# A change to a kernel

A Trainium2 kernel in Tile. Each change is traced through the code before it is run; then its result is given, and at the end why.

## The inputs

From the reference program:

~~~python
D_MODEL = 1024
BATCH = 1
SEQ = 256
DEPTH = 2
CHUNK = 64
Q_BLOCK = 128
EPS = 1e-6
MAX_OFFSET = 4096
HG_HEADS = 4
HG_DK = 128
HG_DV = 128
HG_WIDTH = HG_HEADS * HG_DV
MLA_HEADS = 8
MLA_NOPE = 64
MLA_ROPE = 32
MLA_V = 64
MLA_Q_LORA = 384
MLA_KV_LORA = 256
MLA_DQK = MLA_NOPE + MLA_ROPE
MLA_WIDTH = MLA_HEADS * MLA_V
ROPE_BASE = 10000.0
N_EXPERTS = 16
N_GROUPS = 4
EXPERTS_PER_GROUP = N_EXPERTS // N_GROUPS
TOPK_GROUPS = 1
TOP_K = 2
D_EXPERT = 512
IN_SIZES = (HG_HEADS * HG_DK,
            HG_HEADS * HG_DK,
            HG_HEADS * HG_DV,
            HG_WIDTH,
            MLA_Q_LORA,
            MLA_KV_LORA,
            MLA_ROPE,
            2 * D_MODEL)
IN_COLS = int(sum(IN_SIZES))
IN_SPLITS = tuple(int(v) for v in np.cumsum(IN_SIZES)[:-1])
kernel_name = "hybrid_hgrn2_mla_grouped_moe_adaln"
_drawn_inputs = setup_inputs
def setup_inputs(seed: int = 0) -> dict:
    key = jax.random.key(seed)
    ks = jax.random.split(key, 24)
    f32 = jnp.float32
    D = D_MODEL
    def nrm(k, shape, scale):
        return jax.random.normal(k, shape, f32) * scale
    positions = (jax.random.randint(ks[2], (BATCH, 1), 0, MAX_OFFSET, dtype=jnp.int32)
                 + jnp.arange(SEQ, dtype=jnp.int32)[None, :]).astype(jnp.int32)
    return {
        "x": nrm(ks[0], (BATCH, SEQ, D), 1.0),
        "c": nrm(ks[1], (BATCH, D), 1.0),
        "positions": positions,
        "ada_w": nrm(ks[3], (DEPTH, D, 6 * D), 0.5 * D ** -0.5),
        "ada_b": nrm(ks[4], (DEPTH, 6 * D), 0.02),
        "norm1_g": 1.0 + nrm(ks[5], (DEPTH, D), 0.02),
        "w_in": nrm(ks[6], (DEPTH, D, IN_COLS), D ** -0.5),
        "hg_lb_logits": nrm(ks[7], (DEPTH, HG_HEADS * HG_DK), 1.0),
        "hg_norm_g": 1.0 + nrm(ks[8], (DEPTH, HG_WIDTH), 0.02),
        "q_norm_g": 1.0 + nrm(ks[9], (DEPTH, MLA_Q_LORA), 0.02),
        "w_q_up": nrm(ks[10], (DEPTH, MLA_Q_LORA, MLA_HEADS * MLA_DQK), MLA_Q_LORA ** -0.5),
        "kv_norm_g": 1.0 + nrm(ks[11], (DEPTH, MLA_KV_LORA), 0.02),
        "w_kv_up": nrm(ks[12], (DEPTH, MLA_KV_LORA, MLA_HEADS * (MLA_NOPE + MLA_V)), MLA_KV_LORA ** -0.5),
        "w_br_a": nrm(ks[13], (DEPTH, HG_WIDTH, D), HG_WIDTH ** -0.5),
        "w_br_b": nrm(ks[14], (DEPTH, MLA_WIDTH, D), MLA_WIDTH ** -0.5),
        "w_out": nrm(ks[15], (DEPTH, D, D), D ** -0.5),
        "norm2_g": 1.0 + nrm(ks[16], (DEPTH, D), 0.02),
        "w_router": nrm(ks[17], (D, N_EXPERTS), D ** -0.5),
        "router_bias": nrm(ks[18], (N_EXPERTS,), 0.01),
        "w_gate": nrm(ks[19], (DEPTH, N_EXPERTS, D, D_EXPERT), D ** -0.5),
        "w_up": nrm(ks[20], (DEPTH, N_EXPERTS, D, D_EXPERT), D ** -0.5),
        "w_down": nrm(ks[21], (DEPTH, N_EXPERTS, D_EXPERT, D), D_EXPERT ** -0.5),
        "final_g": 1.0 + nrm(ks[22], (D,), 0.02),
    }
def setup_inputs(seed=0):
    import zlib
    import numpy as np
    out = dict(_drawn_inputs(seed))
    spreads = {}
    factors = {'norm1_g': 4.41,
     'hg_lb_logits': 3.821,
     'hg_norm_g': 3.752,
     'q_norm_g': 4.211,
     'kv_norm_g': 6.71,
     'final_g': 8.104,
     'norm2_g': 2.849}
    for name, (base, spread) in spreads.items():
        noise = np.random.default_rng([zlib.crc32(name.encode()), seed]).standard_normal(out[name].shape)
        drawn = base * np.exp(spread * noise) if base else spread * noise
        out[name] = __import__('jax').numpy.asarray(drawn.astype(out[name].dtype))
    for name, factor in factors.items():
        out[name] = (out[name] * factor).astype(out[name].dtype)
    return out
~~~

## The kernel

This version passes the check below. Parts that the changes do not touch are left out, as marked.

~~~python
from contextlib import ExitStack
import numpy as np
import concourse.bass as bass
import concourse.tile as tile
from concourse import mybir
from concourse._compat import with_exitstack
F32 = mybir.dt.float32
F32R = mybir.dt.float32r
U8 = mybir.dt.uint8
BF16 = mybir.dt.bfloat16
I32 = mybir.dt.int32
AF = mybir.ActivationFunctionType
ALU = mybir.AluOpType
AX = mybir.AxisListType
ENG = mybir.EngineType
P = 128
T = 256
NT = T // P
D = 1024
J = D // P
DEPTH = 2
EPS = 1e-6
HEADS = 4
LEVELS = (1, 2, 4, 8, 16, 32, 64)
MH = 8
NOPE = 64
ROPE = 32
DQK = NOPE + ROPE
MV = 64
QL = 384
KVL = 256
E = 16
NG = 4
CAP = 64
F = 512
FJ = F // P
IN_COLS = 4768
C_Q, C_F, C_V, C_HG, C_CQ, C_KV, C_KR, C_G = 0, 512, 1024, 1536, 2048, 2432, 2688, 2720
N_LAT = QL + KVL + ROPE
NW = 4
SEC = 8192
HALF = SEC // 2
QUART = SEC // 4
QD = D // 4
BIG = 1e30
MAGIC = 12582912.0
INV2PI = 0.15915494309189535
PI2_A, PI2_B, PI2_C = 6.28125, 0.0019350051879882812, 3.019916e-07
PI_F = 3.1415925
_VEC = [("ident", P), ("iota", CAP), ("mb", 1), ("swap", P), ("inv", 1), ("sgn", 1), ("four", 1), ("lt4", 16),
# ... lines 51 to 53 left out
_AT = {}
for _n, _w in _VEC:
    _AT[_n] = (sum(w for m, w in _VEC[:len(_AT)]), _w)
N_VEC = sum(w for _, w in _VEC)
N_MSK = P * (len(LEVELS) + 2)
SECTIONS = ("qf", "vg", "ga", "gb", "br", "out")
def _constants():
# ... lines 61 to 63 left out
    c["iota"] = np.tile(1 + np.arange(CAP), (P, 1))
    c["mb"] = np.where(i[:, None] < 64, -BIG, 0.0)
    c["swap"] = np.eye(P)[i ^ 16]
    half = ROPE // 2
    inv = np.power(10000.0, -np.arange(half) / half).astype(np.float32)
    c["inv"] = inv[i % half][:, None]
    c["sgn"] = np.where(i % ROPE < half, -1.0, 1.0)[:, None]
    c["four"] = np.where(i % 32 == 0, 1.0, 0.0)[:, None]
    k = np.arange(4)
    c["lt4"] = np.tile((k[None, :] < k[:, None]).reshape(1, 16), (P, 1))
    s, t = i[:, None], i[None, :]
    m = [s == t]
    for n in LEVELS:
        m.append((s // (2 * n) == t // (2 * n)) & ((s // n) % 2 == 0) & ((t // n) % 2 == 1))
    m.append(s < t)
    return c, np.concatenate(m, axis=1).astype(np.float32)
def _rows(w, lead=0):
    *a, r, n = w.shape
    k = r // P
    w = w.reshape(*a, k, P, n)
    return np.moveaxis(w, -2, -3)
def _lay_out(v):
    parts, msk = _constants()
    def cols(a):
        a = a.reshape(-1, P)
        return a.T
# ... lines 90 to 98 left out
    def pick(*spans):
        return np.concatenate([w_in[..., a:b] for a, b in spans], axis=-1)
    lat = pick((C_CQ, C_G)).reshape(DEPTH, P, 2, J // 2 * N_LAT).transpose(0, 2, 1, 3)
    br = np.concatenate([_rows(v["w_br_a"]), _rows(v["w_br_b"])], axis=2)
    secs = [pick((C_F, C_F + 512), (C_Q, C_Q + 512)), pick((C_HG, C_HG + 512), (C_V, C_V + 512)), pick((C_G, C_G + D)),
            pick((C_G + D, C_G + 2 * D)), br, _rows(v["w_out"])]
    wb = np.stack([a.reshape(DEPTH, P, J, 2, 512).transpose(0, 3, 1, 2, 4).reshape(DEPTH, 2, P, HALF) for a in secs],
                  axis=1)
    q = _rows(v["w_q_up"]).reshape(DEPTH, P, 3, MH, DQK)
# ... lines 108 to 111 left out
    ada = _rows(w[:1, :, :2 * D]).reshape(P, J, 8, QD)
    ada = np.moveaxis(ada, 2, 0).reshape(2, 4, P, QUART)
    adat = np.moveaxis(w.transpose(0, 2, 1).reshape(DEPTH, 24, 2, P, D), 2, 3).reshape(DEPTH, 6, 4, P, QUART)
    we = np.empty((DEPTH, E // 2, 3, P, SEC), np.float32)
    for i, n in enumerate(("w_gate", "w_up", "w_down")):
        w = _rows(v[n])
        w = w.reshape(DEPTH, E // 2, 2, *w.shape[2:])
        w = w.transpose(0, 1, 3, 4, 2, 5)
        if i == 2:
            w = w.reshape(DEPTH, E // 2, P, FJ, 2, 4, 256).transpose(0, 1, 2, 5, 3, 4, 6)
        we[:, :, i] = w.reshape(DEPTH, E // 2, P, SEC)
    xT = np.moveaxis(v["x"][0].reshape(T, J, P), 0, 2).transpose(1, 0, 2)
    d = {"x": xT, "pos": v["positions"], "vec": vec, "msk": msk, "lat": lat, "wb": wb,
         "wq": wq, "wkv": wkv.reshape(DEPTH, P, -1), "ada": ada,
         "adat": adat, "crow": v["c"], "we": we}
    return {k: np.ascontiguousarray(a) for k, a in d.items()}
def _ap(t, dims):
    return bass.AP(tensor=t.tensor, offset=t.offset, ap=[t.ap[0]] + [list(d) for d in dims])
@with_exitstack
def trunk(ctx: ExitStack, tc: tile.TileContext, x, pos, vec_in, msk_in, lat_in, wb, wq_in, wkv_in, ada_in, adat_in, crow_in, we,
          out, stop=None):
    nc = tc.nc
    pe, ve, ac, gp = nc.tensor, nc.vector, nc.scalar, nc.gpsimd
    one = ctx.enter_context(tc.tile_pool(name="one", bufs=1))
    wk = ctx.enter_context(tc.tile_pool(name="wk", bufs=1))
    ps = ctx.enter_context(tc.tile_pool(name="ps", bufs=8, space=bass.MemoryType.PSUM))
    uid = [0]
    def nm(s):
        uid[0] += 1
        return f"{s}_{uid[0]}"
    def bank():
        return ps.tile([P, 512], F32, tag="bank", name=nm("bank"))
    def t2(name, shape=None, dt=F32):
        return wk.tile(shape or [P, 2, T], dt, tag="t2", bufs=6, name=nm(name))
    def solo(tag, shape, dt=F32):
        return wk.tile(shape, dt, tag=tag, bufs=1, name=nm(tag))
    def mm(o, l, r, start, stop):
        pe.matmul(o, l, r, start=start, stop=stop)
    size = {t: HALF for t in ("A0", "A1", "B0", "B1", "C0", "C1", "x0", "x1")}
    size.update(r0=QUART, r1=QUART, hA=QUART, vm=QUART // 2, attn=QUART // 2)
    free = set(size) - {"vm", "attn", "hA"}
    blocked = {"C0", "C1", "x0", "x1"}
    held = {}
    def load(o, src):
        tc.keep_in_program_order(nc.sync.dma_start(o, src))
    def fetch(key, tag, src, at=0, cuts=1):
        assert tag in free, (key, tag)
        free.discard(tag)
        n = src.shape[-1]
        t = wk.tile([P, size[tag]], F32, tag=tag, bufs=1, name=nm("_".join(map(str, key)) + tag))
        o = t if len(src.shape) == 2 else t.rearrange("p (q n) -> p q n", n=n)
        for c in range(cuts):
            c = slice(c * n // cuts, (c + 1) * n // cuts)
            load(o[..., c], src[..., c])
        held.setdefault(key, []).append((at, t, tag))
    vec = one.tile([P, N_VEC], F32, name="vec")
    nc.sync.dma_start(vec, vec_in)
    def v_(name, i=0, n=None):
        o, w = _AT[name]
        return vec[:, o + i:o + (i + n if n else w)]
    crow = one.tile([P, D], F32, name="crow")
    nc.sync.dma_start(crow, bass.AP(tensor=crow_in.tensor, offset=crow_in.offset, ap=[[0, P], [1, D]]))
    xT = one.tile([P, J, T], F32, name="xT")
    nc.sync.dma_start(xT, x)
    posi = solo("vm", [P, T], I32)
    nc.sync.dma_start(posi, bass.AP(tensor=pos.tensor, offset=pos.offset, ap=[[0, P], [1, T]]))
    msk = one.tile([P, len(LEVELS) + 1, P], U8, name="msk")
    ident, swap = v_("ident"), v_("swap")
    first = {(i, q): wk.tile([P, HALF], F32, tag=t, bufs=1, name=f"first{i}{q}")
             for i, q, t in ((1, 0, "B1"), (0, 0, "B0"), (1, 2, "C0"), (0, 2, "x0"))}
    def first_load(h):
        for q in (h, h + 1):
            for i in (1, 0):
                nc.sync.dma_start(first[i, h][:, (q - h) * QUART:(q - h + 1) * QUART], ada_in[i, q])
    first_load(0)
    ada_at = {0: [(0, 2), (0, 3), (0, 4), (0, 5), (1, 0), (1, 1)], 1: [(1, 2), (1, 3), (1, 4), (1, 5)]}
    todo, atodo, layer = [], [], [-1]
    for l in range(DEPTH):
        todo.append([("sec", l, n, h) for n in ("lat",) + SECTIONS for h in range(2)])
        todo.append([("moe", l, p, i, h) for p in range(E // 2) for i in range(3) for h in range(2)
                     if (p, i, h) != (0, 2, 1)])
    def issue():
        while todo and not todo[0]:
            todo.pop(0)
        for n, part in enumerate(todo[:2]):
            while part:
                key = part[0]
                if key[0] == "sec":
                    tags = ("A0", "A1", "B0") if key[2] in ("lat", "qf") else ("A0", "A1")
                elif key[1] > layer[0] or n and todo[0] and (todo[0][0][0] == "moe" or todo[0][0][2] in ("lat", "qf")):
                    break
                else:
                    tags = ("B0", "B1", "C0", "C1", "x0", "x1") + (() if n and todo[0] else ("A0", "A1"))
                s = [t for t in tags if t in free and t not in blocked]
                if not s:
                    break
                part.pop(0)
                if key[0] == "sec":
                    _, l, name, h = key
                    fetch(key, s[0], lat_in[l, h] if name == "lat" else wb[l, SECTIONS.index(name), h],
                          cuts=4 if key == ("sec", 1, "lat", 0) else 1)
                    if key == ("sec", 0, "lat", 0):
                        first_load(2)
                else:
                    _, l, p, i, h = key
                    fetch(key[:4], s[0], we[l, p, i][:, h * HALF:(h + 1) * HALF], h * HALF,
                          cuts=(1 if p < E // 2 - 1 else 4 if (i, h) in ((1, 1), (2, 1)) else 2))
            if part and part[0][0] == "moe":
                break
        while atodo:
            s = [t for t in ("r0", "r1") if t in free]
            if not s:
                break
            key = atodo.pop(0)
            fetch(key, s[0], adat_in[key[1:]])
    def early(l):
        at = HALF
        for t in ("vm", "attn", "r1"):
            free.add(t)
            fetch(("moe", l, 0, 2), t, we[l, 0, 2][:, at:at + size[t]], at)
            at += size[t]
    def late(l):
        free.add("hA")
        fetch(("moe", l, 1, 1), "hA", we[l, 1, 1][:, HALF:HALF + QUART], HALF)
    def take(*key):
        return held[key][0][1]
    def done(*key):
        free.update(tag for _, _, tag in held.pop(key))
        issue()
    again, used_up = {}, {}
    def spent(l, p, i, j):
        for e in list(held["moe", l, p, i]):
            at, t, tag = e
            n = t.shape[1]
            if not at <= j * 1024 < at + n:
                continue
            if p == 0 and n == HALF:
                if tag not in again:
                    again[tag] = todo[0].pop(0)
                _, a, b, c, h = again[tag]
                q = slice(j * 1024 - at, (j + 1) * 1024 - at)
                if q.start >= QUART or (b, c, h) != (1, 1, 1):
                    load(t[:, q], we[a, b, c][:, h * HALF:(h + 1) * HALF][:, q])
            used_up[tag] = used_up.get(tag, 0) + 1024
            if used_up[tag] == n:
                del used_up[tag]
                held["moe", l, p, i].remove(e)
                if tag in again:
                    _, a, b, c, h = again.pop(tag)
                    o = QUART if (b, c, h) == (1, 1, 1) else 0
                    held.setdefault(("moe", a, b, c), []).append((h * HALF + o, t[:, o:], tag))
                else:
                    free.add(tag)
        issue()
    def own(*tags):
        for t in tags:
            assert t in free, t
            blocked.add(t)
    def disown(*tags):
        blocked.difference_update(tags)
        issue()
    def section(l, name):
        def cols(k, c):
            w = take("sec", l, name, c // 512).rearrange("p (k n) -> p k n", k=J)
            return w[:, k:k + 4, c % 512:c % 512 + P]
        return cols
    def expert(l, p, i, o):
        at, t, _ = max((x for x in held["moe", l, p, i] if x[0] <= o), key=lambda x: x[0])
        return t, o - at
    one1 = one.tile([P, 1], F32, name="one1")
    gp.memset(one1, 1.0)
    ones = one1.to_broadcast([P, P])
    epsb = one.tile([P, 1], F32, name="epsb")
    gp.memset(epsb, EPS)
    one1b = one.tile([P, 1], BF16, name="one1b")
    gp.memset(one1b, 1.0)
    onesb = one1b.to_broadcast([P, P])
    ca = one.tile([P, J], F32, name="ca")
    ac.activation(ca, v_("c"), AF.Silu)
    ac.activation(crow, crow, AF.Silu)
    mod = [one.tile([P, 6, J], F32, name=f"mod{l}") for l in range(DEPTH)]
    def ada_sum(l, s, q, w, part):
        b = bank()
        for j in range(J):
            g = 32 * (j % 4)
            op = pe.matmul(b[g:g + 32, :QD], ca[:, j:j + 1].to_broadcast([P, 32]), w[:, j * QD:(j + 1) * QD],
                           start=j < 4, stop=j >= 4, tile_position=(0, g))
            if j == 0:
                tc.keep_in_program_order(op)
        ac.copy(part, b[:, :QD])
        return l, s, q, part, v_("four")
    def ada_finish(l, s, q, part, col):
        b = bank()
        for j in range(2):
            mm(b[:, j:j + 1], part[:, j * P:(j + 1) * P], col, True, True)
        ve.tensor_add(mod[l][:, s, 2 * q:2 * q + 2], b[:, :2], v_("adab", (l * 6 + s) * J + 2 * q, 2))
    def ada_steps(sections, wait, gap):
# ... lines 309 to 321 left out
    def warm(col, func=AF.Sqrt):
        w = wk.tile([P, 1], F32, tag="warm", bufs=2, name=nm("warm"))
        ac.activation(w, col, func, bias=epsb, scale=0.0)
    def square_sum(b, q):
        sq = t2("sq")
        ac.activation(sq, xT[:, 2 * q:2 * q + 2, :], AF.Square)
        for i in range(2):
            mm(b[:, :T], ones, sq[:, i, :], q + i == 0, q + i == 4)
    def rstd(b):
        r = t2("rstd", [P, T])
        ac.activation(r, b[:, :T], AF.Sqrt, bias=epsb, scale=1.0 / D)
        ve.reciprocal(r, r)
        return r
    def normed(b):
        r = rstd(b)
        hs = []
        for j in range(0, J, 2):
            hs.append(t2("h"))
            ve.tensor_mul(hs[-1], xT[:, j:j + 2, :], r.unsqueeze(1).to_broadcast([P, 2, T]))
        return hs
    def split(hi, lo, src, eng=ve):
        return ac.copy(hi, src), eng.tensor_tensor(lo, src, hi, ALU.subtract)
    lb = one.tile([P, 2, HEADS], F32, name="lb")
    oml = one.tile([P, 2, HEADS], F32, name="oml")
    tri = one.tile([P, P], BF16, name="tri")
    cosT = one.tile([P, T], F32, name="cosT")
    sinT = one.tile([P, T], F32, name="sinT")
# ... lines 349 to 380 left out
    def masks():
        trif, mskf = t2("trif", [P, P]), solo("vm", [P, len(LEVELS) + 1, P])
        nc.sync.dma_start(trif, msk_in[:, N_MSK - P:])
        nc.sync.dma_start(mskf, msk_in[:, :N_MSK - P].rearrange("p (n t) -> p n t", t=P))
        gp.tensor_copy(tri, trif)
        gp.tensor_copy(msk, mskf)
# ... lines 387 to 391 left out
    def first_mod(h, modulate):
        last = None
        for q in (h, h + 1):
            for i in (1, 0):
                part = wk.tile([P, QD], F32, tag="acc", bufs=2, name=nm("part"))
# ... lines 397 to 405 left out
    def mixer(l, hs, after):
# ... lines 407 to 411 left out
        load(wq, wq_in[l, :, :n].rearrange("p (k n) -> p k n", k=3))
        load(wqr, wq_in[l, :, n:].rearrange("p (k n) -> p k n", k=3))
        HG, GQ = (wk.tile([P, HALF], F32, tag=t, bufs=1, name=nm(t)) for t in ("C0", "C1"))
        fT, qs, hg, vh = (HG[:, i * 1024:(i + 1) * 1024].rearrange("p (h t) -> p h t", h=HEADS) for i in range(4))
# ... lines 416 to 418 left out
        QK = GQ[:, 2048:4096].rearrange("p (a h t) -> p a h t", a=2, h=HEADS)
        load(wkv, wkv_in[l].rearrange("p (k n) -> p k n", k=2))
        sh1, sc1, g1 = (mod[l][:, s, :] for s in (0, 1, 2))
        hh = solo("hA", [P, J, T], F32R)
        hl = solo("hB", [P, J, T], F32R)
        a = wk.tile([P, J], F32, tag="acol", bufs=2, name=nm("acol"))
        n1g = v_("n1g", l * J, J)
        def scale_col(js):
            ve.scalar_tensor_tensor(a[:, js], sc1[:, js], 1.0, n1g[:, js], op0=ALU.add, op1=ALU.mult)
        def scaled(j, r):
            h = t2("h")
            for i in range(2):
                k = j + i
                ve.scalar_tensor_tensor(h[:, i, :], xT[:, k, :], a[:, k:k + 1], r, op0=ALU.mult, op1=ALU.mult)
                ac.activation(hh[:, k, :], h[:, i, :], AF.Identity, bias=sh1[:, k:k + 1])
                ve.scalar_tensor_tensor(hl[:, k, :], h[:, i, :], sh1[:, k:k + 1], hh[:, k, :],
                                        op0=ALU.add, op1=ALU.subtract)
        def modulate(j):
            js, h = slice(j, j + 2), hs[j // 2]
            scale_col(js)
            for i in range(2):
                k = j + i
                ac.activation(hh[:, k, :], h[:, i, :], AF.Identity, bias=sh1[:, k:k + 1], scale=a[:, k:k + 1])
                ve.tensor_scalar(h[:, i, :], h[:, i, :], a[:, k:k + 1], sh1[:, k:k + 1], op0=ALU.mult, op1=ALU.add)
            ve.tensor_tensor(hl[:, js, :], h, hh[:, js, :], ALU.subtract)
        aside = []
        def tick():
            for g in list(aside):
                if next(g, aside) is aside:
                    aside.remove(g)
        W = solo("x1", [P, NW, 2, 4, P], F32R)
        unit = [0]
        def wunit(src, eng=ve):
            u = unit[0] % NW
            unit[0] += 1
            v = [W[:, u, i] for i in range(2)]
            if src.shape[1] < 4:
                v = [a.rearrange("p k n -> p (k n)").rearrange("p (k n) -> p k n", k=2) for a in v]
            if len(src.shape) == 4:
                split(*(a.rearrange("p k (d n) -> p k d n", d=4) for a in v), src)
            else:
                for op in split(*v, src, eng):
                    if eng is gp:
                        tc.keep_in_program_order(op)
            tick()
            return v
        def product(w, x, k0, o, first, last):
            wh, wl = w
            for k in range(4):
                for q, (a, b) in enumerate(((wh, x[0]), (wh, x[1]), (wl, x[0]))):
                    pe.matmul(o, a[:, k, :], b[:, k0 + k, :], start=first and k == 0 and q == 0,
                              stop=last and k == 3 and q == 2)
        def dense(w, c0, x, o, ks=(0, 4), kx=0):
            for n, k in enumerate(ks):
                product(wunit(w(k, c0)), x, k - kx, o, n == 0, n == len(ks) - 1)
        def pair(w, c0, x, **kw):
            b = bank()
            for i in range(2):
                dense(w, c0 + i * P, x, b[:, i * T:(i + 1) * T], **kw)
            return b
        def gemm(lhs, rhs, n, o):
            for k in range(n):
                mm(o, lhs(k), rhs(k), k == 0, k == n - 1)
        hx = (hh, hl)
        k0 = QL + KVL
        cq = HG[:, 3072:3840].rearrange("p (b t) -> p b t", b=3)
        ckv = HG[:, 2048:2560].rearrange("p (b t) -> p b t", b=2)
        lat = [cq[:, 0, :], cq[:, 1, :], cq[:, 2, :], ckv[:, 0, :], ckv[:, 1, :]]
        bs = [bank() for _ in range(6)]
        ready = []
        if l == 0:
            for _ in first_mod(0, modulate):
                pass
            second = first_mod(2, modulate)
        else:
            scale_col(slice(0, J))
            w = take("sec", l, "lat", 0)[:, :4 * N_LAT].rearrange("p (k n) -> p k n", k=4)
            for k in range(4):
                if k == 2:
                    r = rstd(sums[-1])
                ready.append(wunit(w[:, k, :4 * P].rearrange("p (i n) -> p i n", i=4), gp))
            for j in range(0, J, 2):
                scaled(j, r)
            second = iter(())
        for k in (0, 4):
            w = take("sec", l, "lat", k // 4)[:, :4 * N_LAT].rearrange("p (k n) -> p k n", k=4)
            for j, (wh, wl) in enumerate(ready):
                for i in range(4):
                    for q, (a, b) in enumerate(((wh, hh), (wl, hh), (wh, hl))):
                        pe.matmul(bs[i][:, :T], a[:, i, :], b[:, j, :], start=j == 0 and q == 0, stop=False)
            for i in range(len(ready), 6):
                if i < 5:
                    src = w[:, :, i * P:(i + 1) * P]
                else:
                    src = w[:, :, k0:k0 + ROPE].unsqueeze(2).to_broadcast([P, 4, 4, ROPE])
                product(wunit(src), hx, k, bs[i][:, :T], k == 0, k == 4)
                if k == 0 and i:
                    next(second, None)
            ready = []
            done("sec", l, "lat", k // 4)
            if k == 0:
                atodo.extend(("ada", *a, q) for a in ada_at[l] for q in range(4))
                issue()
        if l == 0:
            masks()
        aside.append(ada_steps(ada_at[l], 6, 2 if l == 0 else 3))
        for i in range(5):
            ac.copy(lat[i], bs[i][:, :T])
        kr = t2("kr")
        ac.copy(kr[:, 0, :], bs[5][:, :T])
        qkT = solo("x0", [P, 2, MH, T])
        qT, kT = qkT[:, 0], qkT[:, 1]
        def kr_rope():
            b = bank()
            mm(b[:, :T], swap, kr[:, 0, :], True, True)
            rows = slice(64, 96)
            ve.tensor_mul(kr[rows, 1, :], kr[rows, 0, :], cosT[rows])
            ve.tensor_mul(kr[rows, 0, :], b[rows, :T], sinT[rows])
            ve.tensor_add(kr[rows, 0, :], kr[rows, 0, :], kr[rows, 1, :])
            ac.copy(kT[rows], kr[rows, 0, :].unsqueeze(1).to_broadcast([32, MH, T]))
        sqs = []
        for i, n in ((0, 2), (2, 1), (3, 2)):
            sqs.append(t2("lsq"))
            ac.activation(sqs[-1][:, :n, :], ckv if i == 3 else cq[:, i:i + n, :], AF.Square)
        w = section(l, "qf")
        fb = [pair(w, 256 * i, hx) for i in range(2)]
        done("sec", l, "qf", 0)
        b = bank()
        for i, (q, k) in enumerate(((0, 0), (0, 1), (1, 0), (2, 0), (2, 1))):
            mm(b[:, :T] if i < 3 else b[:, T:], ones, sqs[q][:, k, :], i in (0, 3), i in (2, 4))
        r = t2("lr")
        ac.activation(r[:, 0, :], b[:, :T], AF.Sqrt, bias=epsb, scale=1.0 / QL)
        ac.activation(r[:, 1, :], b[:, T:], AF.Sqrt, bias=epsb, scale=1.0 / KVL)
        def lat_norm():
            for i in range(2):
                for t in range(NT):
                    ve.reciprocal(r[:, i, t * P:(t + 1) * P], r[:, i, t * P:(t + 1) * P])
                    yield
            for i in range(5):
                gcol = v_("qng", 3 * l + i, 1) if i < 3 else v_("kvng", 2 * l + i - 3, 1)
                ve.scalar_tensor_tensor(lat[i], lat[i], gcol, r[:, i // 3, :], op0=ALU.mult, op1=ALU.mult)
                yield
        kr_rope()
        norm = lat_norm()
        aside.append(norm)
        for i in range(2):
            ac.activation(fT[:, 2 * i:2 * i + 2, :], fb[i], AF.Sigmoid)
# ... lines 566 to 574 left out
        ve.tensor_scalar(QK[:, 1], fT, -1.0, 1.0, op0=ALU.mult, op1=ALU.add)
        ve.tensor_scalar(qs, qs, P ** -0.5, None, op0=ALU.mult)
        ve.tensor_mul(QK[:, 0], qs, fT)
        rb_, sb_ = bank(), bank()
# ... lines 579 to 582 left out
        def up(wt, xs, dst):
            for i in range(2):
                b = bank()
                for h in range(2):
                    n = 2 * i + h
                    gemm(lambda k: wt[:, k, n * P:(n + 1) * P], lambda k: xs[k], len(xs), b[:, h * T:(h + 1) * T])
                for q in range(2):
                    ac.copy(dst[0:64, 4 * i + q:4 * i + q + 3:2, :],
                            b[64 * q:64 * q + 64, :].rearrange("p (h t) -> p h t", h=2))
# ... lines 592 to 609 left out
        attn = solo("attn", [P, NT, HEADS, P])
# ... lines 611 to 614 left out
        def odd(t, n):
            m = LEVELS[n]
            return t.rearrange("p (b m) -> p b m", m=2 * m)[:, :, m:]
        def diagonal():
            for t in range(NT):
                b = bank()
                for h in range(HEADS):
                    mm(b[:, h * P:(h + 1) * P], QK[:, 1, h, t * P:(t + 1) * P], qs[:, h, t * P:(t + 1) * P],
                       True, True)
                ve.copy_predicated(attn[:, t], msk[:, 0, :].unsqueeze(1).to_broadcast([P, HEADS, P]),
                                   b.rearrange("p (h t) -> p h t", h=HEADS))
        def level_products(n):
            m = LEVELS[n]
            b = bank()
            for t in range(NT):
                for h in range(HEADS):
                    o = b[:, (t * HEADS + h) * 64:(t * HEADS + h + 1) * 64]
                    mm(o.rearrange("p (b m) -> p b m", m=m), QK[:, 1, h, t * P:(t + 1) * P],
                       odd(QK[:, 0, h, t * P:(t + 1) * P], n), True, True)
            nb = 64 // m
            mk = odd(msk[:, n + 1, :], n).unsqueeze(1).to_broadcast([P, NT * HEADS, nb, m])
            ve.copy_predicated(odd(attn.rearrange("p t h k -> p (t h k)"), n).rearrange("p (x b) m -> p x b m", b=nb),
                               mk, b.rearrange("p (x b m) -> p x b m", b=nb, m=m))
        def level_update(n):
            m = LEVELS[n]
            nb = HEADS * T // (2 * m)
            v = _ap(QK[:, 0], [[HEADS * T - m, 2], [2 * m, nb], [1, m]])
            v = bass.AP(tensor=v.tensor, offset=v.offset + m, ap=v.ap)
            f = _ap(tot[n], [[1, 2], [2, nb], [0, m]])
            ve.tensor_mul(v, v, f)
            if n < 6:
                ve.tensor_mul(tot[n + 1], tot[n][:, 0::2], tot[n][:, 1::2])
        ob = solo("o9", [P, 2, 4, T], F32R)
        scale = DQK ** -0.5
        def scores(t, hs):
# ... lines 650 to 656 left out
            mx = wk.tile([P, 4], F32, tag="mx", bufs=2, name=nm("mx"))
            sm = wk.tile([P, 4], F32, tag="sm", bufs=2, name=nm("sm"))
# ... lines 659 to 689 left out
        def gate(w, g, i):
            b = pair(w, 256 * i, hx)
            ac.activation(g[:, 2 * i:2 * i + 2, :], b, AF.Tanh, scale=0.5)
# ... lines 693 to 813 left out
        hg1 = wk.tile([P, J], F32, tag="hg1", bufs=1, name=nm("hg1"))
        ve.tensor_scalar(hg1, g1, 0.5, None, op0=ALU.mult)
# ... lines 816 to 830 left out
    def moe(l):
        sh2, sc2, g2 = (mod[l][:, s, :] for s in (3, 4, 5))
        acol = wk.tile([P, J], F32, tag="acol", bufs=2, name=nm("acol"))
        ve.scalar_tensor_tensor(acol, sc2, 1.0, v_("n2g", l * J, J), op0=ALU.add, op1=ALU.mult)
        small = wk.tile([P, 512], F32, tag="acc", bufs=2, name=nm("small"))
        used = [0]
        def sm(shape, name, dt=F32):
            if dt != F32:
                return wk.tile(shape, dt, tag=name, bufs=1, name=nm(name))
            n = int(np.prod(shape[1:]))
            v = small[:, used[0]:used[0] + n]
            used[0] += n
            return v.rearrange("p (a b) -> p a b", b=shape[2]) if len(shape) == 3 else v
# ... lines 844 to 875 left out
        ve.tensor_reduce(rt, ssq, axis=AX.X, op=ALU.add)
# ... lines 877 to 880 left out
        TE = [P, NT, E]
        TG = [P, NT, NG]
# ... lines 883 to 886 left out
        hth, htl = solo("hB", [P, NT, J, P], F32R), solo("r0", [P, NT, J, P], F32R)
# ... lines 888 to 894 left out
        def ahead(v, n, o):
            sh = [P, n, 4, 4]
            vi, vj = v.unsqueeze(3).to_broadcast(sh), v.unsqueeze(2).to_broadcast(sh)
            c = cmp[:, :32 * n].rearrange("p (n i j) -> p n i j", n=n, i=4)
            gt, eq = c[..., 0:4], c[..., 4:8]
            ve.tensor_tensor(eq, vj, vi, ALU.is_equal)
            ve.tensor_tensor(eq, eq, lt4.unsqueeze(1).to_broadcast(sh), ALU.mult)
            ve.tensor_tensor(gt, vj, vi, ALU.is_gt)
            ve.tensor_reduce(o, c, axis=AX.X, op=ALU.add)
# ... lines 904 to 907 left out
        ve.scalar_tensor_tensor(top, e4, 2.0, b4, op0=ALU.is_lt, op1=ALU.mult)
# ... lines 909 to 920 left out
        cw, left, den = sm(TE, "cw"), sm(TE, "left"), sm([P, NT], "den")
        rank = rk[:, :NT * E].rearrange("p (t e) -> p t e", t=NT)
        rq = sm(TE, "rq")
        ve.scalar_tensor_tensor(rq, rank, 1.0, selb, op0=ALU.add, op1=ALU.mult)
        def one_hot(p):
            oh = t2("oh", [P, NT, 4, CAP], F32R)
            sh = [P, 4, CAP]
            for t in range(NT):
                ve.tensor_tensor(oh[:, t], v_("iota").unsqueeze(1).to_broadcast(sh),
                                 rq[:, t, 2 * p:2 * p + 4].unsqueeze(2).to_broadcast(sh), ALU.is_equal)
            return oh.rearrange("p t a s -> p t (a s)")
        oh = one_hot(0)
        for (t, i), b in bx.items():
            js = slice(4 * i, 4 * i + 4)
            op = ve.scalar_tensor_tensor(htl[:, t, js, :], b.rearrange("p (q d) -> p q d", q=4), rv[:, t:t + 1],
                                         hth[:, t, js, :], op0=ALU.mult, op1=ALU.subtract)
            tc.keep_in_program_order(op)
        ve.tensor_mul(cw, sc, selb)
        ve.tensor_reduce(den, cw, axis=AX.X, op=ALU.add)
        ve.reciprocal(den, den)
        ve.tensor_mul(cw, cw, den.unsqueeze(2).to_broadcast(TE))
        ve.scalar_tensor_tensor(left, rank, float(CAP), cw, op0=ALU.is_ge, op1=ALU.mult)
        cmax = sm([P, 1], "cmax")
        ve.tensor_reduce(cmax, rk[:, 2 * E:3 * E], axis=AX.X, op=ALU.max)
        cmaxi = sm([P, 1], "cmaxi", I32)
        ve.tensor_copy(cmaxi, cmax)
        sr = wk.tile([P, 512], F32R, tag="acc", bufs=2, name=nm("sr"))
        identr = sr[:, :P]
        cws = sr[:, P:P + 2 * NT * E].rearrange("p (i t e) -> p i t e", i=2, t=NT)
        ve.tensor_copy(identr, ident)
        split(cws[:, 0], cws[:, 1], cw)
        xe = solo("o9", [P, J, 2, P])
        wcol = sm([P, E // 2], "wcol")
        def build_scatter(p, oh):
            b = bank()
            for q in range(2):
                for t in range(NT):
                    mm(b[:, q * T + t * P:q * T + (t + 1) * P], oh[:, t, q * P:(q + 1) * P], identr, True, True)
            ac.copy(St[p // 4][:, p % 4:p % 4 + 2, :], b.rearrange("p (q t) -> p q t", q=2))
        def weights(p, oh):
            b = bank()
            for q in range(2):
                for n in range(4):
                    e = 2 * (p + q)
                    mm(b[:, 2 * q:2 * q + 2], oh[:, n // 2, q * P:(q + 1) * P], cws[:, n % 2, n // 2, e:e + 2],
                       n == 0, n == 3)
            for q in range(2):
                h = slice(64 * q, 64 * q + 64)
                ve.tensor_copy(wcol[h, p:p + 2], b[h, q:q + 3:2])
        def gather(oh, chunks=range(4), ahead=1):
            for c in range(0, len(chunks), ahead):
                bs = [(i, bank()) for i in chunks[c:c + ahead]]
                for x in (hth, htl):
                    for i, b in bs:
                        for q in range(2):
                            for n in range(2):
                                mm(b[:, q * T:(q + 1) * T], x[:, n, 2 * i + q, :], oh[:, n], x is hth and q == n == 0,
                                   x is htl and q == n == 1)
                for i, b in bs:
                    for q in range(2):
                        j, bq = 2 * i + q, b[:, q * T:(q + 1) * T]
                        o = xe[:, j].rearrange("p a s -> p (a s)")
                        if q:
                            ac.activation(o, bq, AF.Identity, bias=sh2[:, j:j + 1], scale=acol[:, j:j + 1])
                        else:
                            ve.tensor_scalar(o, bq, acol[:, j:j + 1], sh2[:, j:j + 1], op0=ALU.mult, op1=ALU.add)
        def pair_mm(x, i, p, middle=None):
            b = bank()
            for j in range(J):
                if middle:
                    middle(j)
                for q in range(2):
                    w, o = expert(l, p, i, (2 * j + q) * 512)
                    pe.matmul(b[64 * q:64 * q + 64, :], x(j, q), w[:, o:o + 512],
                              start=(j == 0), stop=(j == J - 1), tile_position=(0, 64 * q))
                spent(l, p, i, j)
            return b
        def down(x, p, b, c, n):
            for j in range(FJ):
                for q in range(2):
                    w, o = expert(l, p, 2, c * 2048 + (2 * j + q) * 256)
                    pe.matmul(b[64 * q:64 * q + 64].rearrange("p (c n) -> p c n", n=256)[:, c % 2:c % 2 + n],
                              x[:, j, 64 * q:64 * q + 64], _ap(w[:, o:o + 256], [[2048, n], [1, 256]]),
                              start=(j == 0), stop=(j == FJ - 1), tile_position=(0, 64 * q))
                for k in range(c, c + n) if j % 2 else ():
                    spent(l, p, 2, 2 * k + j // 2)
        def scatter(p, chunks=range(4)):
            for i in chunks:
                b = bank()
                for q in range(2):
                    j = 2 * i + q
                    for n in range(2):
                        mm(b[:, q * T:(q + 1) * T], yv[:, n, j * P:(j + 1) * P], St[p // 4][:, p % 4, :],
                           n == 0, n == 1)
                for q in range(2):
                    j = 2 * i + q
                    ve.scalar_tensor_tensor(xT[:, j, :], b[:, q * T:(q + 1) * T], g2[:, j:j + 1],
                                            xT[:, j, :], op0=ALU.mult, op1=ALU.add)
        def overflow():
            over = nc.values_load(cmaxi[0:1, 0:1], engines=[ENG.SP, ENG.Activation, ENG.DVE, ENG.PE, ENG.Pool],
                                  min_val=0, max_val=T)
            room = [t for t in ("C0", "C1", "x0", "x1", "B1") if t in free][:2]
            with tc.If(over > CAP):
                both = solo(room[0], [P, 2, J * T])
                hT = both[:, 0].rearrange("p (j t) -> p j t", j=J)
                htok = both[:, 1].rearrange("p (t j d) -> p t j d", t=NT, j=J)
                ve.tensor_add(htok, hth, htl)
                for t in range(NT):
                    for i in range(2):
                        b = bank()
                        for q in range(4):
                            pe.transpose(b[:, q * P:(q + 1) * P], htok[:, t, 4 * i + q, :], ident)
                        for q in range(4):
                            j = 4 * i + q
                            ve.tensor_scalar(hT[:, j, t * P:(t + 1) * P], b[:, q * P:(q + 1) * P],
                                             acol[:, j:j + 1], sh2[:, j:j + 1], op0=ALU.mult, op1=ALU.add)
                with tc.For_i(0, E // 2, 1) as p:
                    for q in range(2):
                        spill(l, p, q, hT, left[:, :, q::2], g2, room[1])
        def rest(j):
            if j in (2, 4):
                gather(oh, (j // 2 + 1,))
        gather(oh, (0, 1), 2)
        for p in range(E // 2):
            xs = lambda j, q: xe[:, j, p % 2, 64 * q:64 * q + 64]
            bg = pair_mm(xs, 0, p, None if p else rest)
            if p == E // 2 - 1:
                overflow()
            he = t2("he", [P, FJ, P])
            sg = t2("sg", [P, FJ, P])
            ac.activation(sg, bg.rearrange("s (j f) -> s j f", j=FJ), AF.Silu)
            last = p == E // 2 - 1
            if last:
                scatter(p - 1)
            bu = pair_mm(xs, 1, p)
            ve.tensor_tensor(he, bu.rearrange("s (j f) -> s j f", j=FJ), sg, ALU.mult)
            if p == 0:
                weights(0, oh)
            if p % 2 and p + 1 < E // 2:
                oh = one_hot(p + 1)
                gather(oh)
                weights(p + 1, oh)
                build_scatter(p + 1, oh)
            b = bank()
            for j in range(FJ):
                pe.transpose(b[:, j * P:(j + 1) * P], he[:, j, :], ident)
            heT = t2("heT", [P, FJ, P])
            ac.copy(heT, b.rearrange("p (j s) -> p j s", j=FJ))
            if p and not last:
                scatter(p - 1)
            wc = wcol[:, p:p + 1]
            def take_out(b, c, n):
                d = slice(c * 256, (c + n) * 256)
                s = slice(c % 2 * 256, (c % 2 + n) * 256)
                ac.activation(yv[:, 0, d], b[:, s], AF.Copy, scale=wc)
                ve.scalar_tensor_tensor(yv[:, 1, d], b[:, s], wc, yv[:, 0, d], op0=ALU.mult, op1=ALU.subtract)
            if last:
                warm(heT[:, 0, 0:1])
            else:
                b0, b1 = bank(), bank()
                down(heT, p, b0, 0, 2)
            if p == 0:
                down(heT, p, b1, 2, 1)
                down(heT, p, b1, 3, 1)
                St = [solo(n, [P, 4, T], F32R) for n in ("vm", "attn")]
                yv = solo("r1", [P, 2, D], F32R)
                build_scatter(0, one_hot(0))
                take_out(b0, 0, 2)
                take_out(b1, 2, 2)
            elif not last:
                take_out(b0, 0, 2)
                down(heT, p, b1, 2, 2)
                take_out(b1, 2, 2)
            else:
                for c in range(4):
                    b = bank()
                    down(heT, p, b, c, 1)
                    take_out(b, c, 1)
                    if c:
                        scatter(p, (c - 1,))
        scatter(p, (3,))
        sums.append(bank())
        for i in range(4):
            square_sum(sums[-1], i)
    def spill(l, p, q, hT, lefts, g2, room):
        w = solo(room, [P, HALF])
        gu = w[:, :2 * J * P].rearrange("p (i j f) -> p i j f", i=2, j=J)
        wd = w[:, 2048:3072]
        ldiag = w[:, 3072:3328].rearrange("p (t d) -> p t d", t=NT)
        lrow, hh = w[:, 3328:3584], w[:, 3584:3840]
        lcol = w[:, 3840:3840 + NT].unsqueeze(2)
        ve.tensor_copy(lcol, lefts[:, :, bass.ds(p, 1)])
        for t in range(NT):
            ve.tensor_scalar(ldiag[:, t, :], ident, lcol[:, t, :], None, op0=ALU.mult)
        b = bank()
        for t in range(NT):
            mm(b[:, t * P:(t + 1) * P], ones, ldiag[:, t, :], True, True)
        ve.tensor_copy(lrow, b[:, :T])
        for fb in range(FJ):
            for i in range(2):
                nc.sync.dma_start(gu[:, i], we[l, bass.ds(p, 1), i].rearrange(
                    "o p (j q f) -> p (o j) q f", j=J, q=2)[:, :, q, fb * P:(fb + 1) * P])
            nc.sync.dma_start(wd.rearrange("p (h n) -> p h n", h=4), we[l, bass.ds(p, 1), 2].rearrange(
                "o p (h j n) -> p (o h) j n", h=4, j=J)[:, :, 2 * fb + q, :])
            b = bank()
            for i in range(2):
                for j in range(J):
                    mm(b[:, i * T:(i + 1) * T], gu[:, i, j, :], hT[:, j, :], j == 0, j == J - 1)
            ac.activation(hh, b[:, :T], AF.Silu)
            ve.tensor_mul(hh, hh, b[:, T:])
            ve.tensor_mul(hh, hh, lrow)
            for j in range(0, J, 2):
                b = bank()
                for i in range(2):
                    mm(b[:, i * T:(i + 1) * T], wd[:, (j + i) * P:(j + i + 1) * P], hh, True, True)
                for i in range(2):
                    ve.scalar_tensor_tensor(xT[:, j + i, :], b[:, i * T:(i + 1) * T], g2[:, j + i:j + i + 1],
                                            xT[:, j + i, :], op0=ALU.mult, op1=ALU.add)
    def final():
        o, xg = (solo(t, [P, J, T]) for t in ("hA", "hB"))
        for j in range(J):
            if j < 4:
                gp.tensor_scalar(xg[:, j, :], xT[:, j, :], v_("fg", j, 1), None, op0=ALU.mult)
            else:
                ac.activation(xg[:, j, :], xT[:, j, :], AF.Copy, scale=v_("fg", j, 1))
        r = rstd(sums[-1])
        for j, eng in zip((4, 0, 2, 6), (gp, ve, ve, ve)):
            js = slice(j, j + 2)
            eng.tensor_tensor(o[:, js, :], xg[:, js, :], r.unsqueeze(1).to_broadcast([P, 2, T]), ALU.mult)
        for j in (0, 2, 4, 6):
            nc.sync.dma_start(out[:, j:j + 2, :], o[:, j:j + 2, :])
# ... lines 1152 to 1155 left out
    for l in range(DEPTH):
        m = moe(l)
        mixer(l, hs0, m)
        if stop == f"mix{l}":
            nc.sync.dma_start(out, xT)
            return
        for _ in m:
            pass
        if stop == f"moe{l}":
            nc.sync.dma_start(out, xT)
            return
    final()
def kernel(**inputs):
# ... lines 1169 to 1172 left out
    for name, a in _lay_out(inputs).items():
        arrays[f"in_{name}"] = a
        args.append(nc.dram_tensor(f"in_{name}", a.shape, mybir.dt.from_np(a.dtype), kind="ExternalInput").ap())
    out = nc.dram_tensor("out_x", (P, J, T), F32, kind="ExternalOutput").ap()
# ... lines 1177 to 1182 left out
~~~

## The check

Each version is built for the chip and then run in the instruction-level simulator with its race detector on. The run must end, and the outputs must be finite and agree with the reference within bounds. A version can fail by a data race, a semaphore race, a deadlock, NaN or inf, wrong values, a read of memory that it has not written, or a refusal by the build. The simulator fills memory that was never written with NaN and refuses most reads of bytes that still belong to an earlier tile. Tile gives a tile its slot at its first write; tiles of one tag take their slots in the order in which the code first writes them, while other ready work may be reordered; a deadlock over slots is found when the kernel is built.

## Change 1, to the kernel above

~~~diff
--- before.py
+++ after.py
@@ -496,7 +496,7 @@
             for k in range(4):
                 if k == 2:
                     r = rstd(sums[-1])
-                ready.append(wunit(w[:, k, :4 * P].rearrange("p (i n) -> p i n", i=4), gp))
+                ready.append(wunit(w[:, k, :4 * P].rearrange("p (i n) -> p i n", i=4)))
             for j in range(0, J, 2):
                 scaled(j, r)
             second = iter(())
@@ -1019,24 +1019,21 @@
         def overflow():
             over = nc.values_load(cmaxi[0:1, 0:1], engines=[ENG.SP, ENG.Activation, ENG.DVE, ENG.PE, ENG.Pool],
                                   min_val=0, max_val=T)
-            room = [t for t in ("C0", "C1", "x0", "x1", "B1") if t in free][:2]
             with tc.If(over > CAP):
-                both = solo(room[0], [P, 2, J * T])
-                hT = both[:, 0].rearrange("p (j t) -> p j t", j=J)
-                htok = both[:, 1].rearrange("p (t j d) -> p t j d", t=NT, j=J)
-                ve.tensor_add(htok, hth, htl)
+                hT = solo("hA", [P, J, T])
                 for t in range(NT):
                     for i in range(2):
                         b = bank()
                         for q in range(4):
-                            pe.transpose(b[:, q * P:(q + 1) * P], htok[:, t, 4 * i + q, :], ident)
+                            for n, x in enumerate((hth, htl)):
+                                mm(b[:, q * P:(q + 1) * P], x[:, t, 4 * i + q, :], identr, n == 0, n == 1)
                         for q in range(4):
                             j = 4 * i + q
                             ve.tensor_scalar(hT[:, j, t * P:(t + 1) * P], b[:, q * P:(q + 1) * P],
                                              acol[:, j:j + 1], sh2[:, j:j + 1], op0=ALU.mult, op1=ALU.add)
                 with tc.For_i(0, E // 2, 1) as p:
                     for q in range(2):
-                        spill(l, p, q, hT, left[:, :, q::2], g2, room[1])
+                        spill(l, p, q, hT, left[:, :, q::2], g2)
         def rest(j):
             if j in (2, 4):
                 gather(oh, (j // 2 + 1,))
@@ -1052,22 +1049,26 @@
             last = p == E // 2 - 1
             if last:
                 scatter(p - 1)
+            nxt = p + 1 if p % 2 and not last else None
+            if nxt:
+                oh = one_hot(nxt)
             bu = pair_mm(xs, 1, p)
             ve.tensor_tensor(he, bu.rearrange("s (j f) -> s j f", j=FJ), sg, ALU.mult)
             if p == 0:
                 weights(0, oh)
-            if p % 2 and p + 1 < E // 2:
-                oh = one_hot(p + 1)
+            if nxt:
                 gather(oh)
-                weights(p + 1, oh)
-                build_scatter(p + 1, oh)
+                weights(nxt, oh)
+                build_scatter(nxt, oh)
+            elif p and not last:
+                scatter(p - 1, (0, 1))
             b = bank()
             for j in range(FJ):
                 pe.transpose(b[:, j * P:(j + 1) * P], he[:, j, :], ident)
             heT = t2("heT", [P, FJ, P])
             ac.copy(heT, b.rearrange("p (j s) -> p j s", j=FJ))
             if p and not last:
-                scatter(p - 1)
+                scatter(p - 1, range(4) if nxt else (2, 3))
             wc = wcol[:, p:p + 1]
             def take_out(b, c, n):
                 d = slice(c * 256, (c + n) * 256)
@@ -1102,13 +1103,12 @@
         sums.append(bank())
         for i in range(4):
             square_sum(sums[-1], i)
-    def spill(l, p, q, hT, lefts, g2, room):
-        w = solo(room, [P, HALF])
-        gu = w[:, :2 * J * P].rearrange("p (i j f) -> p i j f", i=2, j=J)
-        wd = w[:, 2048:3072]
-        ldiag = w[:, 3072:3328].rearrange("p (t d) -> p t d", t=NT)
-        lrow, hh = w[:, 3328:3584], w[:, 3584:3840]
-        lcol = w[:, 3840:3840 + NT].unsqueeze(2)
+    def spill(l, p, q, hT, lefts, g2):
+        gu, w = solo("r0", [P, 2, J, P]), solo("hB", [P, QUART])
+        wd = w[:, 0:1024]
+        ldiag = w[:, 1024:1280].rearrange("p (t d) -> p t d", t=NT)
+        lrow, hh = w[:, 1280:1536], w[:, 1536:1792]
+        lcol = w[:, 1792:1792 + NT].unsqueeze(2)
         ve.tensor_copy(lcol, lefts[:, :, bass.ds(p, 1)])
         for t in range(NT):
             ve.tensor_scalar(ldiag[:, t, :], ident, lcol[:, t, :], None, op0=ALU.mult)
~~~

### Trace

1. The hunks in order.
 - Mixer, l = 1: `wunit(..., gp)` becomes `wunit(...)`. This moves the low-half subtract from Pool to DVE and drops `keep_in_program_order` for that split. It touches x1 (W), units 0 to 3.
 - `overflow`: `room` goes and `hT` becomes a tile of tag hA. `htok` and the add go, and each fp32 transpose becomes two accumulating F32R matmuls against `identr`.
 - The loop over `p`: `one_hot(nxt)` moves ahead of `pair_mm(xs, 1, p)` (tag t2). On even p, `scatter(p - 1)` is cut into chunks (0, 1) and (2, 3) around the transposes (tag bank, yv, St, xT).
 - `spill`: one `HALF` tile becomes `gu` in r0 and `w` in hB, with new column offsets.

2. The wunit change. `eng=ve` is the default, so `split` issues `ac.copy(hi, src)` and `ve.tensor_tensor(lo, src, hi, ALU.subtract)`. The source is [P, 4, 128], and `v` is `W[:, u, i]`, also [P, 4, 128]. Both inputs of the subtract lie in SBUF and start at partition 0, so the Trainium skill's hazard of DVE inputs in different quadrants is absent. Could a unit be overwritten before use? Four calls take u = 0, 1, 2, 3. The fifth call, in the loop `for i in range(len(ready), 6)`, wraps to u = 0 after the matmuls that read `ready[0]` are written in the code. W is a Tile tile, so the write after read is tracked. `keep_in_program_order` fixed only a scheduling position; the data edges hi to lo to matmul remain. `rstd` at k == 2 has its own t2 tile and no link to W. This holds.

3. `hT` in hA. [P, 8, 256] fp32 is 2048 words, equal to `QUART`, the size of tag hA. Who holds hA at p = 7? `late` fetched columns HALF to HALF+QUART of ("moe", l, 1, 1) into it. `spent(l, 1, 1, j)` for j = 4 and 5 consumes 2048 words, and `free.add(tag)` follows during p = 1. `issue` offers only A, B, C, x and r tags, so nobody refetches hA. The next tenants are `hh` of layer 1 or `o` in `final`, both later in code order.

4. The matmuls in the If. `mm(b[:, q*P:(q+1)*P], x[:, t, 4*i+q, :], identr, n == 0, n == 1)`: the stationary operand is [128 tokens, 128 features] and the moving one is the identity, so the output is x transposed, features by tokens, the same layout as the transpose gave. Both operands are F32R. For q = 0: hth starts, htl adds. For q = 1 the start clears the bank's written bits, but group q = 0 is already closed, and its data stays, as the Trainium skill's PSUM page states. So the four groups run one after another in disjoint columns without loss. The sum hth + htl forms in fp32, as `gather` already does.
 Is `identr` still alive? It is `sr[:, :P]`, tag acc, bufs 2, written by `ve.tensor_copy(identr, ident)`. The other acc tile is `small`, which holds `left`. No printed line takes a third acc tile between `sr` and p = 7. The tile's life simply extends from the build at p = 5 to the If.

5. r0 and hB in `spill`. `gu` is [P, 2, 8, 128] = 2048 words and r0 is `QUART`. `w` is 2048 words and hth is 2*8*128 = 2048 words. The offsets are wd 0 to 1024, ldiag to 1280, lrow to 1536, hh to 1792, lcol 1792 and 1793: disjoint and in bounds. Each part is written before it is read: lcol by the copy, ldiag by the scalar multiply, lrow from PSUM, gu and wd by DMA, hh by Silu.
 Are hth and htl still needed? Their last readers are `gather` and the If. The last gather is for nxt = 6, at p = 5. `overflow` runs at p = 7, and its matmuls come before the loop in the code, so the old contents are dead when `spill` writes.

6. Could the slots deadlock? hth and htl were allocated outside the If, their last reads are in it, and new tiles of their tags are first written in the For inside it. The release depends on all accessors, all of which stand earlier than the loop in code order, so no cycle of dependence exists. No later code uses hth or htl. In the loop each `solo` waits for the former tile of its own body, the same pattern `w` had in `room`. How the builder places a release whose last accessor is in an inner block is not shown; this remains a residual risk, not a printed fault.
 Could an adaln prefetch sit in r0? `atodo` gets entries only in `mixer`. htl is already in r0 during the moe, and step lines that drain `ada_steps` are partly left out; the next entries come in mixer 1, after the overflow of layer 0.

7. `oh` moved up. p = 1: nxt = 2, and `oh = one_hot(2)` precedes `pair_mm(xs, 1, 1)`. Its sources, `rq` and iota, are long finished. Does an earlier reader want the old `oh`? `weights(0, oh)` runs only at p = 0, where nxt is None, and `rest` is called only inside the p = 0 gate product. Order of first writes on t2: sg, oh, he, heT, against sg, he, oh, heT before. With six slots the new oh needs none of the slots of the current sg; earlier tiles (heT of p - 1, old oh) have all their readers earlier in code. No wait points forward. `gather(oh)`, which overwrites xe, still follows `pair_mm(xs, 1, p)`, so xs is not clobbered.

8. The cut scatter, by hand.
 - p = 1: nxt = 2, all four chunks of scatter(0).
 - p = 2: chunks 0 and 1 of scatter(1), then 2 and 3.
 - p = 5: nxt = 6, all four of scatter(4).
 - p = 6: two and two of scatter(5).
 - p = 7: last, nxt None; the `elif` is false, and scatter(6) ran earlier.
 Each chunk runs once. yv holds p - 1 until `take_out(b0, 0, 2)` later in the same trip. St for p - 1 is not overwritten: at p = 3 `build_scatter(4)` writes St[1][:, 0:2] while scatter(2) reads St[0][:, 2]. Banks: bu is read by the he multiply before the scatter's DVE adds in code order, then each scatter bank is freed by those adds. With eight banks and releases that stand earlier, PE and DVE form no cycle.

9. Remaining references. `room` is gone from both the signature of `spill` and its only printed call. `hT`, `left`, `g2` and `acol` keep their shapes. Removing `htok` removes only the wait for its add; Tile now derives waits on hth and htl directly, and `bx`'s writes to htl precede by many trips. No tag grows, so no space sum is needed.

10. Weighing. No printed line yields a fault. The riskiest new access is `spill`'s write into r0 and hB over htl and hth; it is closed by the last `gather` being at p = 5 and the If's matmuls preceding the loop. The residue is the slot release across the If and For scopes. The forecast is a pass.

Verdict before the run: it passes the check (chance of passing: 77 in 100).

### Result

The version deadlocked.

~~~text
DeadlockException: Deadlock detected!
Tile hB_407_3727 (needed by I-3714, BassTileLoopBlock from kernel.py::1034) is waiting for a slot of tag 'hB' of pool 'wk' (bufs=1); all of that tag's slots are held by hB_245_2577.
If the tiles on a line above must be live at the same time, raise bufs= for their tag or give some of them another tag.
  line 1177, in kernel: with tile.TileContext(nc) as tc:
~~~

## Trying a fix

The message says that `hB_407_3727`, needed by the loop block of line 1034 (`with tc.For_i(0, E // 2, 1) as p:`), waits for the only slot of tag hB, held by `hB_245_2577`. The new tile is `w` of `spill`, the holder `hth`. `hth` was made outside `tc.If`, and the If's matmuls still read it. The If is scheduled as one unit, so the release of `hth` follows the whole If, which contains the waiting loop. Step 6 wrongly took the code order of the reads as enough. `gu` in r0 over `htl` is the same slip. Set off by the new `solo` line of `spill`. A repair needs scratch of a tag emptied before the If: one `HALF` tag from `free`, as before the change, holds both parts. `hT` may stay in hA, whose weights are spent at p = 1.

~~~diff
--- before.py
+++ after.py
@@ -1020,4 +1020,5 @@
             over = nc.values_load(cmaxi[0:1, 0:1], engines=[ENG.SP, ENG.Activation, ENG.DVE, ENG.PE, ENG.Pool],
                                   min_val=0, max_val=T)
+            room = [t for t in ("C0", "C1", "x0", "x1", "B1") if t in free][0]
             with tc.If(over > CAP):
                 hT = solo("hA", [P, J, T])
@@ -1034,5 +1035,5 @@
                 with tc.For_i(0, E // 2, 1) as p:
                     for q in range(2):
-                        spill(l, p, q, hT, left[:, :, q::2], g2)
+                        spill(l, p, q, hT, left[:, :, q::2], g2, room)
         def rest(j):
             if j in (2, 4):
@@ -1104,6 +1105,8 @@
         for i in range(4):
             square_sum(sums[-1], i)
-    def spill(l, p, q, hT, lefts, g2):
-        gu, w = solo("r0", [P, 2, J, P]), solo("hB", [P, QUART])
+    def spill(l, p, q, hT, lefts, g2, room):
+        both = solo(room, [P, HALF])
+        gu = both[:, :QUART].rearrange("p (i j f) -> p i j f", i=2, j=J)
+        w = both[:, QUART:]
         wd = w[:, 0:1024]
         ldiag = w[:, 1024:1280].rearrange("p (t d) -> p t d", t=NT)
~~~

No tile first written inside the If now needs hB or r0, so `hth` and `htl` can be released after it. `gu` takes columns 0 to 2048 of the room tile and `w` the next 2048, of which 1794 are used. The version before the change found two such free tags at this call; one suffices now. The remaining risks are the longer life of `identr` in tag acc and a fault in the moved `one_hot` or cut scatter that the deadlock hid; neither shows in the printed lines. Chance of passing: 87 in 100.

The patched version passed the check.

The run confirms that with hB and r0 out of `spill` the build finishes and the outputs agree; the patched version was not run on a chip. It does not test the r0 half alone, and it does not show whether the `If` branch was taken. The patch cures the fault for the check. It gives up only the part of the change that freed `spill` from `room`: one `HALF` tag is again needed. No other printed place needs mending. That hA is empty by then rests on a call of `late` that is not printed.

## Why change 1 failed

The rule comes from Tile's documented behaviour: a tile's release depends on all its accessors, and an `If` is scheduled as one discrete unit. A slot held by an outer tile that is read in the `If` therefore cannot be had inside that `If`.

Before the change `ve.tensor_add(htok, hth, htl)` also read both tiles there. What protected the lines was that `both` and `w` took tags from `room`.

On a chip. The build stops while the instructions are being ordered, so no program exists and nothing reaches a chip.

The trace in hindsight. Step 6 asked the right question and closed it wrongly. It said "The release depends on all accessors, all of which stand earlier than the loop in code order, so no cycle of dependence exists." That assumed a release could fall between the matmuls and the loop, inside the `If`. The printed `with tc.If(over > CAP):` encloses both the `mm` reads of `hth` and the `For_i` that calls `spill`, which shows the cycle before the run.

Step 6 also called the new tiles "the same pattern `w` had in `room`". That does not hold for the first tile of the tag in the loop: a `room` tag came from `free`, so no tile opened under it before the `If` was read in the `If`, while hB and r0 were held by tiles that were. The patched version goes back to such a tag.

Step 5 proved the old contents dead by code order, which settles the data but not the slot. Step 10 repeated that as the closing line. Steps 6 and 10 also left the slot release as a residue and said that no printed line yields a fault, though the cycle could be read from the printed lines.

To carry over. When a change makes a tile inside a `tc.If` take a tag, check that not every slot of that tag is held by a tile first written outside and read or written in that `If`; such a tile's release cannot come before the block ends.
